# A change to a kernel

A Trainium2 kernel in raw Bass. Each change is traced through the code before it is run; then its result is given, and at the end why.

## The inputs

From the reference program:

~~~python
D_MODEL = 1024
BATCH = 1
SEQ = 256
DEPTH = 1
HEAD_DIM = 64
A_Q_HEADS = D_MODEL // HEAD_DIM
A_KV_HEADS = A_Q_HEADS // 4
A_HALF_WINDOW = 128
B_GROUPS = ((128, 1), (512, 4), (2048, 16))
B_HEADS_PER_GROUP = 4
B_N_HEADS = B_HEADS_PER_GROUP * len(B_GROUPS)
TOTAL_BIAS_HEADS = A_Q_HEADS + B_N_HEADS
N_BUCKETS = 32
MAX_DISTANCE = 1024
N_EXPERTS = 32
TOP_K = 4
D_FF = D_MODEL
SWIGLU_LIMIT = 7.0
SWIGLU_ALPHA = 1.702
EPS = 1e-5
NEG_INF = -1e30
A_Q_W = A_Q_HEADS * HEAD_DIM
A_KV_W = A_KV_HEADS * HEAD_DIM
B_QKV_W = B_N_HEADS * HEAD_DIM
B_OUT_W = B_HEADS_PER_GROUP * HEAD_DIM
IN_WIDTHS = (A_Q_W, A_KV_W, A_KV_W, B_QKV_W, B_QKV_W, B_QKV_W, D_MODEL, D_MODEL)
IN_WIDTH = sum(IN_WIDTHS)
kernel_name = "hybrid_gated_window_dilated_attn_moe"
_drawn_inputs = setup_inputs
def setup_inputs(seed: int = 0) -> dict:
    key = jax.random.key(seed)
    ks = jax.random.split(key, 20)
    nrm = jax.random.normal
    f32 = jnp.float32
    Ly = DEPTH
    return {
        "x": nrm(ks[0], (BATCH, SEQ, D_MODEL), f32),
        "norm_mix": 1.0 + 0.02 * nrm(ks[1], (Ly, D_MODEL), f32),
        "w_in": nrm(ks[2], (Ly, D_MODEL, IN_WIDTH), f32) * D_MODEL ** -0.5,
        "b_in": 0.02 * nrm(ks[3], (Ly, IN_WIDTH), f32),
        "sinks": 0.5 * nrm(ks[4], (Ly, A_Q_HEADS), f32),
        "rel_bias": 0.2 * nrm(ks[5], (N_BUCKETS, TOTAL_BIAS_HEADS), f32),
        "w_branch_a": nrm(ks[6], (Ly, A_Q_W, D_MODEL), f32) * A_Q_W ** -0.5,
        "w_branch_b": nrm(ks[7], (Ly, B_OUT_W, D_MODEL), f32) * B_OUT_W ** -0.5,
        "w_out": nrm(ks[8], (Ly, D_MODEL, D_MODEL), f32) * D_MODEL ** -0.5,
        "norm_ffn": 1.0 + 0.02 * nrm(ks[9], (Ly, D_MODEL), f32),
        "router_w": nrm(ks[10], (Ly, D_MODEL, N_EXPERTS), f32) * D_MODEL ** -0.5,
        "router_b": 0.01 * nrm(ks[11], (Ly, N_EXPERTS), f32),
        "w_gate": nrm(ks[12], (Ly, N_EXPERTS, D_MODEL, D_FF), f32) * D_MODEL ** -0.5,
        "b_gate": 0.01 * nrm(ks[13], (Ly, N_EXPERTS, D_FF), f32),
        "w_up": nrm(ks[14], (Ly, N_EXPERTS, D_MODEL, D_FF), f32) * D_MODEL ** -0.5,
        "b_up": 0.01 * nrm(ks[15], (Ly, N_EXPERTS, D_FF), f32),
        "w_down": nrm(ks[16], (Ly, N_EXPERTS, D_FF, D_MODEL), f32) * D_FF ** -0.5,
        "b_down": 0.01 * nrm(ks[17], (Ly, N_EXPERTS, D_MODEL), f32),
        "norm_final": 1.0 + 0.02 * nrm(ks[18], (D_MODEL,), f32),
    }
def setup_inputs(seed=0):
    import zlib
    import numpy as np
    out = dict(_drawn_inputs(seed))
    spreads = {}
    factors = {'sinks': 64.0,
     'b_gate': 25.131,
     'b_up': 36.86,
     'b_down': 24.117,
     'norm_final': 24.43,
     'norm_mix': 2.826,
     'router_b': 4.802}
    for name, (base, spread) in spreads.items():
        noise = np.random.default_rng([zlib.crc32(name.encode()), seed]).standard_normal(out[name].shape)
        drawn = base * np.exp(spread * noise) if base else spread * noise
        out[name] = __import__('jax').numpy.asarray(drawn.astype(out[name].dtype))
    for name, factor in factors.items():
        out[name] = (out[name] * factor).astype(out[name].dtype)
    return out
~~~

## The kernel

This version passes the check below. Parts that the changes do not touch are left out, as marked.

~~~python
from contextlib import ExitStack
import numpy as np
import concourse.bass as bass
from concourse import mybir
F32 = mybir.dt.float32
F32R = mybir.dt.float32r
I32 = mybir.dt.int32
ALU = mybir.AluOpType
ACT = mybir.ActivationFunctionType
AX = mybir.AxisListType
P = 128
BANK = 512
S, D = 256, 1024
TT = S // P
KC = D // P
DH = 64
QA, KVA = 16, 4
HB, NG = 4, 3
# ... lines 19 to 21 left out
NU = QA + HB * NG
BUCKETS, MAX_DISTANCE = 32, 1024
E, TOPK = 32, 4
CAP = 64
# ... lines 26 to 29 left out
T_QA, T_KA, T_VA, T_QB, T_KB, T_VB, T_GA, T_GB, T_END = np.cumsum(
    [0, QA * DH, KVA * DH, KVA * DH, HB * NG * DH, HB * NG * DH, HB * NG * DH, D, D]) // P
IN_WIDTH = int(T_END) * P
SLOT = 2 * D
PIECE = SLOT // KC
_QA, _KA, _VA, _QB, _KB, _VB, _GA, _GB, _WB = (int(t) * P // PIECE for t in (
    T_QA, T_KA, T_VA, T_QB, T_KB, T_VB, T_GA, T_GB, T_END))
ORDER = [*range(_QB, _GA), *range(_KA, _QB), *range(_QA, _KA), *range(_GA, _WB)]
Q_B, K_B, V_B, K_A, V_A, Q_A, GATE_A, GATE_B, W_B = *(ORDER.index(p) for p in (_QB, _KB, _VB, _KA, _VA, _QA, _GA, _GB)), _WB
# ... lines 39 to 45 stand in the diff
RING = 40 // ROWS
PASS_LOADS = E * LOADS
# ... lines 48 to 61 left out
def constants():
# ... lines 63 to 68 left out
    onehot = (t5_buckets(rel)[None, :] == np.arange(BUCKETS)[:, None]).astype(np.float32)
# ... lines 70 to 74 left out
def build(nc, io, out, scratch):
# ... lines 76 to 83 left out
    B_PAIRS = 2 * NG
# ... lines 85 to 97 left out
    def sem(name):
        return ctx.enter_context(nc.semaphore(name))
    def area(at):
        here = [at]
        def place(name, shape, dt=F32):
            t = nc.alloc_sbuf_tensor_at(name, shape, dt, offset=here[0])
            here[0] += -(-int(np.prod(shape[1:])) * 4 // 32) * 32
            return t
        return place, here
    with ctx:
        psum = ctx.enter_context(nc.psum_tensor("psum", [P, 8 * BANK], F32))
        def bank(i, n=1):
# ... lines 110 to 117 stand in the diff
        at_raw = here[0]
        raw = place("raw", [P, RAW, SLOT])
        x_sb = place("x_sb", [P, TT, D])
        at_pieces = here[0]
        pieces = place("pieces", [P, SPLIT, 2, SLOT], F32R)
        piece_hi, piece_lo = pieces[:, :, 0, :], pieces[:, :, 1, :]
        at_qk = here[0]
# ... lines 125 to 130 left out
        at_gates = here[0]
        gates = place("gates", [P, 2, KC, S])
        at_windows = here[0]
# ... lines 134 to 138 left out
        at_mixB_lo = here[0]
# ... lines 140 to 151 left out
        sinks = place("sinks_sb", [P, QA])
        minus_sinks = place("minus_sinks", [P, QA])
# ... lines 154 to 175 left out
        onehot = probs_flat[0:BUCKETS, 0:2 * S]
        table = probs_flat[0:NU, 2 * S:4 * S]
        rel_sb = probs_flat[0:BUCKETS, 4 * S:4 * S + NU]
        value_bias = gates[:, 1].rearrange("p c s -> p (c s)")[:, 0:(KVA + HB * NG) * DH]
        place, here = area(at_qk)
# ... lines 181 to 188 left out
        place, here = area(at_down_bias)
        down_bias = place("down_bias", [E, D])
        place, here = area(at_qk + 4 * D * 4)
# ... lines 192 to 196 left out
        place, here = area(at_windows)
# ... lines 198 to 203 left out
        place, here = area(at_mixB_lo)
        router = place("router", [P, KC, E])
        assert here[0] <= at_mixB_lo + 2 * S * 4
        place, here = area(at_merged)
# ... lines 208 to 212 left out
        at_xT = here[0]
# ... lines 214 to 217 left out
        assert here[0] <= at_merged + 2 * KC * S * 4
        h2T.append(nc.alloc_sbuf_tensor_at("h2T1", [P, KC, P], F32, offset=at_merged))
        squares = [nc.alloc_sbuf_tensor_at(f"squares{i}", [P, D], F32, offset=at) for i, at in enumerate((at_down_bias, at_xT))]
        def raw_place(p):
            return (p - (N_PIECES - RAW)) % RAW
        def split_place(p):
            return p % SPLIT
        at_slot += [at_qk, at_gates, at_raw, at_raw + 2 * SLOT * 4]
        at_slot += [at_pieces + split_place(N_PIECES - SPLIT + i) * 2 * SLOT * 4 for i in range(SPLIT)]
        at_slot = [at + i * ROWS * D * 4 for at in at_slot for i in range(4 // ROWS)]
        assert len(at_slot) == RING and at_qk + 4 * D * 4 <= at_h2
        slot = [nc.alloc_sbuf_tensor_at(f"slot{i}", [P, ROWS, D], F32, offset=at) for i, at in enumerate(at_slot)]
        gain_final = slot[RING // 5][:, 0, :]
        square_in, rows_in, table_in, gu_rows_in, sinks_in = (sem(n) for n in (
            "square_in", "rows_in", "table_in", "gu_rows_in", "sinks_in"))
        x_in = [sem(f"x_in{tt}") for tt in range(TT)]
# ... lines 234 to 239 stand in the diff
        h_done, columns_up, columns_done, table_up, table_done = (sem(n) for n in (
            "h_done", "columns_up", "columns_done", "table_up", "table_done"))
        gu_bias_up, gu_bias_done, hT_up, hT_hi_done, hT_lo_done = (sem(n) for n in (
            "gu_bias_up", "gu_bias_done", "hT_up", "hT_hi_done", "hT_lo_done"))
        table_out = sem("table_out")
        window_in = [sem(f"window_in{i}") for i in range(2)]
        qkv_copied, values_copied, keys_done, gate_copied = (sem(n) for n in (
            "qkv_copied", "values_copied", "keys_done", "gate_copied"))
        scores_up, logits_done, exps_done, norm_done = (sem(n) for n in (
            "scores_up", "logits_done", "exps_done", "norm_done"))
        turned_up, turned_copied, weighed = (sem(n) for n in ("turned_up", "turned_copied", "weighed"))
        gates_done, mix_hi_done, mix_lo_done, branch_b_up, branch_b_done = (sem(n) for n in (
            "gates_done", "mix_hi_done", "mix_lo_done", "branch_b_up", "branch_b_done"))
        products_done, sum_done, merged_hi_done, merged_lo_done = (sem(n) for n in (
            "products_done", "sum_done", "merged_hi_done", "merged_lo_done"))
        moe_in, gain_in, h2_left, h2_right, h2T_up, h2T_left, h2T_right, logits_up, shift_done, exp_done = (sem(n) for n in (
            "moe_in", "gain_in", "h2_left", "h2_right", "h2T_up", "h2T_left", "h2T_right", "logits_up", "shift_done",
            "exp_done"))
        router_done, above_done, edge_done, count_up = (sem(n) for n in (
            "router_done", "above_done", "edge_done", "count_up"))
        chosen_done, rank_up, passes_done, weight_done, weightT_up, weightT_done = (sem(n) for n in (
            "chosen_done", "rank_up", "passes_done", "weight_done", "weightT_up", "weightT_done"))
        slot_in = [sem(f"slot_in{i}") for i in range(RING)]
        last_in = [sem(f"last_in{i}") for i in range(2)]
        used = sem("used")
        first_used, early_in = sem("first_used"), sem("early_in")
        xT_half, gu_half = sem("xT_half"), sem("gu_half")
        gather_half = sem("gather_half")
        pick_done, spread_done, gather_up, xT_done, spreadT_up, spreadT_done = (sem(n) for n in (
            "pick_done", "spread_done", "gather_up", "xT_done", "spreadT_up", "spreadT_done"))
        gu_left, gu_right, guT_up, guT_done, gate_done, sig_done, up_done, gated_done, hidden_done, y_copied = (
            sem(n) for n in ("gu_left", "gu_right", "guT_up", "guT_done", "gate_done", "sig_done", "up_done",
                             "gated_done", "hidden_done", "y_copied"))
        y_up, result_done, y_out = sem("y_up"), sem("result_done"), sem("y_out")
        block = ctx.enter_context(nc.Block())
        def is_value(p):
# ... lines 276 to 281 stand in the diff
            return len(range(i, PASS_LOADS - 1, RING))
        def last_before(n):
            return max(range(n, PASS_LOADS, RING))
# ... lines 285 to 290 stand in the diff
            return windows[:, w % 2, i, iq * P:iq * P + S]
        def mixed(j):
            return (mixB_hi[:, j, :], mixB_lo[:, j, :]) if j < 2 else (mixA_hi[:, j - 2, :], mixA_lo[:, j - 2, :])
        def mix_bank(j):
            return bank(PV[j % 2])[:, 0:S]
        @block.sync
# ... lines 297 to 303 stand in the diff
                elif p == W_B:
                    src = io["w_branch_b"][0].rearrange("(c p) n -> p c n", p=P)
                elif p < W_OUT:
                    n0 = (p - W_A) * PIECE
                    src = io["w_branch_a"][0].rearrange("(c p) n -> p c n", p=P)[:, :, n0:n0 + PIECE]
                else:
                    src = io["w_out"][0].rearrange("(q c p) n -> q p c n", c=2, p=P)[p - W_OUT]
# ... lines 311 to 324 stand in the diff
            sp.dma_start(value_bias[:, KVA * DH:], io["b_in"][:, int(T_VB) * P:int(T_GA) * P].to_broadcast(
                [P, HB * NG * DH])).then_inc(sinks_in, 16)
            weights_of = [io[name][0].rearrange("e (h p c) n -> e h p (c n)", c=ROWS, p=P)
                          for name in ("w_gate", "w_up", "w_down")]
            def load(n, e, j=None):
                j = n % LOADS if j is None else j
                h, w = (j // 2, weights_of[j % 2]) if j < 2 * PARTS else (j - 2 * PARTS, weights_of[2])
                src = w[e, h] if isinstance(e, int) else w[bass.ds(e, 1), h].rearrange("o p n -> (o p) n")
                i, _ = place_of(n)
                sp.dma_start(slot[i][:, :, :].rearrange("p c n -> p (c n)"), src).then_inc(slot_in[i], 16)
            def load_turn(before, i, final=False):
# ... lines 336 to 343 left out
                for k, (e, j) in enumerate(LAST_TWO):
                    n = (HEAD + TURN_EXPERTS - 2) * LOADS + k
                    sp.wait_ge(used, before + i * TURN_LOADS + (n - RING + 1))
                    if k < len(LAST_TWO) - 1:
                        load(n, e, j)
                        continue
# ... lines 350 to 356 left out
                sp.dma_start(slot[n % RING][:, c, :], weights_of[2][n // LOADS, n % LOADS - 2 * PARTS].rearrange(
                    "p (c n) -> p c n", c=ROWS)[:, c, :]).then_inc(arrived, 16)
# ... lines 359 to 387 stand in the diff
            sp.wait_ge(x2_up, TT)
            load_tenth(9)
# ... lines 390 to 417 left out
            sp.dma_start(gain_final, io["norm_final"].unsqueeze(0).to_broadcast([P, D])).then_inc(gain_in, 16)
            for tt in range(TT):
                sp.wait_ge(result_done, tt + 1)
                sp.dma_start(out[0, tt * P:(tt + 1) * P, :], h2[:, tt, :]).then_inc(y_out, 16)
# ... lines 422 to 427 stand in the diff
                    pool.wait_ge(logits_done, w - 1)
                src = bass.AP(scratch.tensor, heads_of(w) * 2 * S, [[1, P], [2 * S, 2], [1, 3 * P]])
                pool.dma_start(windows[:, w % 2, :, :], src).then_inc(window_in[w % 2], 16)
# ... lines 431 to 434 left out
        def _(act):
            squared = [0]
            def root_of_sum(at):
                squared[0] += 1
                act.wait_ge(sumsq_done, squared[0])
                nc.scalar.activation(stats[:, at:at + 1], stats[:, at:at + 1], ACT.Sqrt, bias=eps[:, :],
                                     scale=1.0 / D).then_inc(root_done, 1)
            def split_hi(p):
                if p >= N_PIECES:
                    return
                act.wait_ge(raw_in[p % RAW], 16 * (p // RAW + 1))
                if p >= SPLIT:
                    act.wait_ge(piece_up, p - SPLIT + 1)
                nc.scalar.copy(piece_hi[:, p % SPLIT, :], raw[:, raw_place(p), :]).then_inc(hi_done, 1)
# ... lines 449 to 452 left out
            for tt in range(TT):
# ... lines 454 to 462 stand in the diff
                    act.wait_ge(hT_up, c // 2 + 1)
                g = int(T_END) + c
                nc.scalar.activation(hT_hi[:, c, :], bank(2 + c // 2)[:, (c % 2) * S:(c % 2 + 1) * S], ACT.Copy,
                                     scale=columns[:, g:g + 1]).then_inc(hT_hi_done, 1)
            for p in range(1, SPLIT):
                split_hi(p)
# ... lines 469 to 474 stand in the diff
                        g = 2 * (t - int(T_KA))
                        for half in range(2):
                            r = slice(half * DH, (half + 1) * DH)
                            last = nc.scalar.activation(kaT[r, g + half, :], src[r, k, :], ACT.Identity,
                                                        bias=columns[r, t:t + 1])
                    elif K_B <= p < V_B:
                        last = nc.scalar.activation(kbT[:, t - int(T_KB), :], src[:, k, :], ACT.Identity,
                                                    bias=columns[:, t:t + 1])
                    else:
                        dst = qbT[:, t - int(T_QB), ::-1] if p < K_B else qaT[:, t, ::-1]
                        last = nc.scalar.activation(dst, src[:, k, :], ACT.Identity, bias=columns[:, t:t + 1],
# ... lines 486 to 514 left out
            def gate(i):
                v = gates[:, i].rearrange("p f s -> p (f s)")
# ... lines 517 to 523 stand in the diff
                    copy_piece(p - 1)
                if 0 <= slot_no - 2 < N_PAIRS:
# ... lines 526 to 528 left out
                if p >= 1:
                    split_hi(p - 1 + SPLIT)
# ... lines 531 to 546 left out
            act.wait_ge(piece_up, W_B + 1)
# ... lines 548 to 552 left out
            split_hi(W_B + SPLIT)
            for m in range(W_OUT - W_A):
                act.wait_ge(sum_done, m + 1)
# ... lines 556 to 563 stand in the diff
                nc.scalar.copy(by_chunk(h2[:, tt, 0:BANK]), in_order(bank(Y + 2 * tt))).then_inc(h2_left, 1)
                act.wait_ge(h2_left, tt + 1)
# ... lines 566 to 631 left out
        def _(pe):
            mm, tr = nc.tensor.matmul, nc.tensor.transpose
            def mm3(o, a_hi, a_lo, b_hi, b_lo, first, last, **more):
                mm(o, a_hi, b_hi, start=first, stop=False, **more)
                mm(o, a_hi, b_lo, start=False, stop=False, **more)
                return mm(o, a_lo, b_hi, start=False, stop=last, **more)
# ... lines 638 to 641 left out
            for tt in range(TT):
                pe.wait_ge(h_done, tt + 1)
                for c in range(KC):
                    last = tr(bank(2 + c // 2)[:, (c % 2) * S + tt * P:(c % 2) * S + (tt + 1) * P],
                              h[:, tt, c * P:(c + 1) * P], ident)
                    if tt == TT - 1 and c % 2:
# ... lines 648 to 656 stand in the diff
                if p - 1 > GATE_A:
                    pe.wait_ge(gate_copied, p - 1 - GATE_A)
# ... lines 659 to 679 stand in the diff
                        else:
                            last = mm3(o, hi[:, c, r], lo[:, c, r], hT_hi[:, c, :], hT_lo[:, c, :], c == 0, c == KC - 1)
                last.then_inc(piece_up, 1)
            def scores(w):
# ... lines 684 to 688 left out
                if w >= B_PAIRS:
                    done = Q_A + (w - B_PAIRS) // 2 + 1
                    pe.wait_ge(qkv_copied, done - n_values(done))
                if w >= 1:
                    pe.wait_ge(logits_done, w)
                for iq in range(2):
                    for i in range(2):
                        r = slice(i * DH, (i + 1) * DH)
                        q, k = (qbT[r, t, :], kbT[r, t, :]) if w < B_PAIRS else (qaT[r, t, :], kaT[r, t // 2, :])
                        last = mm(bank(SCORE[i])[:, iq * S:(iq + 1) * S], q[:, iq * P:(iq + 1) * P], k,
# ... lines 699 to 710 left out
            def weigh(w):
# ... lines 712 to 716 left out
                first, final = (w % NG == 0, w % NG == NG - 1) if w < B_PAIRS else (True, True)
                for jt in range(TT):
                    for i in range(2):
# ... lines 720 to 724 left out
                            values = va[:, jt, kv * DH:(kv + 1) * DH]
                        last = mm(mix_bank(j)[i * DH:(i + 1) * DH, :], values, probsT[:, w % 2, i, jt, :],
# ... lines 727 to 736 stand in the diff
                if 0 <= slot_no - 1:
                    turn(slot_no - 1)
# ... lines 739 to 745 stand in the diff
            pe.wait_ge(mix_lo_done, 2)
            def branch_b(k):
                if k >= 2:
                    pe.wait_ge(gate_copied, N_GATE)
                for f in (2 * k, 2 * k + 1):
                    for c in range(2):
                        o = bank(BRANCH_B[k])[:, f % 2 * S:(f % 2 + 1) * S]
                        r = slice(f * P, (f + 1) * P)
                        last = mm3(o, hi[:, c, r], lo[:, c, r], mixB_hi[:, c, :], mixB_lo[:, c, :], c == 0, c == 1)
                last.then_inc(branch_b_up if k < 3 else piece_up, 1)
# ... lines 756 to 762 left out
            for m in range(W_OUT - W_A):
                hi, lo = parts(W_A + m, KC)
# ... lines 765 to 775 left out
                last.then_inc(piece_up, 1)
# ... lines 777 to 802 left out
            for m in range(N_PIECES - W_OUT):
                hi, lo = parts(W_OUT + m, 2)
# ... lines 805 to 817 left out
                if W_OUT + m < N_PIECES - 1:
                    last.then_inc(piece_up, 1)
# ... lines 820 to 829 left out
            mm(bank(RANKS[0])[:, 0:E], tri, chosen[:, 0, :], start=True, stop=True).then_inc(rank_up, 1)
# ... lines 831 to 834 left out
            mm(bank(RANKS[1])[:, 0:E], tri, at_edge[:, 1, :], start=False, stop=True).then_inc(rank_up, 1)
            pe.wait_ge(chosen_done, 2)
            mm(bank(COUNT)[:, 0:E], ones, chosen[:, 0, :], start=True, stop=False)
            mm(bank(COUNT)[:, 0:E], ones, chosen[:, 1, :], start=False, stop=True).then_inc(count_up, 1)
# ... lines 839 to 877 left out
            def gate_up(p, it, odd, pair, n0, later, y_before, gathers, first=False):
                for h in range(PARTS):
# ... lines 880 to 885 left out
                    for c, nb in inner:
# ... lines 887 to 890 left out
                        done = mm(bank(GU + nb)[CAP:P, :], x_k, up[:, c, cols], start=k == 0, stop=k == KC - 1)
                        if k == KC - 1 and nb == 0:
                            done.then_inc(gu_half, 1)
                        if first and k == ROWS // 2 - 1 and nb == 1:
                            done.then_inc(first_used, 1)
                    done.then_inc(used, 2)
# ... lines 897 to 899 left out
            def down_part(o, h, down, values, before_chunk):
                for c in range(ROWS):
                    k = h * ROWS + c
                    before_chunk(k)
                    for half in range(2):
                        done = mm(o[half * CAP:(half + 1) * CAP, :], values[:, k, :],
                                  down[:, c, half * BANK:(half + 1) * BANK], start=k == 0, stop=k == KC - 1)
                done.then_inc(used, 1)
# ... lines 908 to 978 left out
            with pe.Fori(0, n_passes) as p:
                for e in range(HEAD):
                    step(p, e, e * LOADS, 0, first=e == 0, bias=e == HEAD - 1)
# ... lines 982 to 994 left out
        def _(dve):
            v = nc.vector
            done = [0]
            def step(ins):
                done[0] += 1
                ins.then_inc(vec, 1)
                dve.wait_ge(vec, done[0])
            def inverse_rms(at, n):
                dve.wait_ge(root_done, n)
                step(v.reciprocal(stats[:, at:at + 1], stats[:, at:at + 1]))
# ... lines 1005 to 1011 stand in the diff
            v.memset(one[:, :], 1.0).then_inc(one_done, 1)
            for tt in range(TT):
                if tt == 1:
                    dve.wait_ge(columns_up, 1)
                    for t0, t1, scale in ((T_QA, T_KA, SCALE), (T_KA, T_QB, 1.0), (T_QB, T_KB, SCALE), (T_KB, T_END + KC, 1.0)):
                        r = slice(int(t0), int(t1))
                        last = v.tensor_scalar(columns[:, r], bank(COLUMNS)[:, r], scale, None, ALU.mult)
# ... lines 1019 to 1025 stand in the diff
                v.scalar_tensor_tensor(hT_lo[:, c, :], bank(2 + c // 2)[:, (c % 2) * S:(c % 2 + 1) * S],
                                       columns[:, g:g + 1], hT_hi[:, c, :].bitcast(F32), ALU.mult,
                                       ALU.subtract).then_inc(hT_lo_done, 1)
            def copy_gates(p):
                dve.wait_ge(piece_up, p + 1)
                for k in range(2):
                    t = 2 * ORDER[p] + k
                    f = t - int(T_GA)
                    last = v.tensor_scalar(gates[:, f // KC, f % KC, :], bank(PROJ[p % 2])[:, k * S:(k + 1) * S],
                                           columns[:, t:t + 1], None, ALU.add)
                last.then_inc(gate_copied, 1)
            def logits_of(w):
# ... lines 1038 to 1042 left out
                for i in range(2):
                    for iq in range(2):
                        c = 2 * i + iq
                        floor = 3.0e38 if w < B_PAIRS else minus_sinks[:, head + i:head + i + 1]
                        last = v.tensor_tensor_reduce(
                            probs[:, w % PROBS, i, iq, :], bank(SCORE[i])[:, iq * S:(iq + 1) * S], window(w, i, iq), -1.0,
                            floor, ALU.add, ALU.min, minus_peak[:, w, c:c + 1])
                if w >= B_PAIRS:
                    step(last)
                    sk = sinks[:, head:head + 2].unsqueeze(2).to_broadcast([P, 2, 2])
                    v.tensor_tensor(more[:, w, :].rearrange("p (i q) -> p i q", i=2), sk,
                                    minus_peak[:, w, :].rearrange("p (i q) -> p i q", i=2), ALU.add).then_inc(logits_done, 1)
                elif w % NG == NG - 1:
# ... lines 1056 to 1058 left out
                    v.tensor_tensor(more[:, own, :], both[:, 0:1, :].to_broadcast([P, NG, 4]), minus_peak[:, own, :],
                                    ALU.subtract).then_inc(logits_done, 1)
                else:
                    last.then_inc(logits_done, 1)
            def normalise(w):
                if w < B_PAIRS:
                    if w % NG == 0:
                        own = slice(w, w + NG)
                        dve.wait_ge(exps_done, w + NG)
                        step(v.tensor_tensor(total[:, :, :], den[:, own, :], more[:, own, :], ALU.mult))
                        step(v.tensor_reduce(both[:, 1, :], total[:, :, :].rearrange("p g c -> p c g"), AX.X, ALU.add))
                        step(v.reciprocal(both[:, 1, :], both[:, 1, :]))
                        step(v.tensor_tensor(ratio[:, own, :], more[:, own, :], both[:, 1:2, :].to_broadcast([P, NG, 4]),
                                             ALU.mult))
                else:
                    dve.wait_ge(exps_done, w + 1)
                    step(v.tensor_tensor(den[:, w, :], den[:, w, :], more[:, w, :], ALU.add))
                    step(v.reciprocal(ratio[:, w, :], den[:, w, :]))
                for i in range(2):
                    for iq in range(2):
                        c = 2 * i + iq
                        p = probs[:, w % PROBS, i, iq, :]
                        last = v.tensor_scalar(p, p, ratio[:, w, c:c + 1], None, ALU.mult)
                last.then_inc(norm_done, 1)
            def mix_lo(j):
                dve.wait_ge(mix_hi_done, j + 1)
                hi, lo = mixed(j)
                v.tensor_tensor(lo[:, ::-1], mix_bank(j), hi[:, ::-1].bitcast(F32), ALU.subtract).then_inc(mix_lo_done, 1)
            def mixes_after(w):
# ... lines 1088 to 1095 stand in the diff
                r0 = 0 if p == V_A else (1 + p - V_B) * PIECE
                dst = va[:, :, :] if p == V_A else vb[:, :, (p - V_B) * PIECE:(p - V_B + 1) * PIECE]
# ... lines 1098 to 1107 stand in the diff
                    copy_gates(p - 1)
                if 0 <= slot_no + 2 < N_PAIRS:
# ... lines 1110 to 1114 left out
                split_lo(p - 1 + SPLIT)
# ... lines 1116 to 1120 left out
            for k in range(4):
                if k < 3:
                    dve.wait_ge(branch_b_up, k + 1)
                else:
                    dve.wait_ge(piece_up, W_B + 1)
                g = gates[:, 1, 2 * k:2 * k + 2, :].rearrange("p f s -> p (f s)")
                v.tensor_tensor(g, g, bank(BRANCH_B[k]), ALU.mult).then_inc(branch_b_done, 1)
# ... lines 1128 to 1130 left out
            split_lo(W_B + SPLIT)
            dve.wait_ge(gates_done, 2)
            for m in range(W_OUT - W_A):
                dve.wait_ge(piece_up, W_A + m + 1)
# ... lines 1135 to 1137 left out
                v.tensor_tensor(products[:, m % 2, :], g[:, 0, :], bank(BRANCH_A[m % 2]), ALU.mult).then_inc(products_done, 1)
                dve.wait_ge(products_done, m + 1)
                dve.wait_ge(branch_b_done, 4)
                v.tensor_tensor(products[:, m % 2, :], products[:, m % 2, :], g[:, 1, :], ALU.add).then_inc(sum_done, 1)
                dve.wait_ge(sum_done, m + 1)
                dve.wait_ge(merged_hi_done, m + 1)
                v.tensor_tensor(mergedT_lo[:, 2 * m:2 * m + 2, :].rearrange("p c s -> p (c s)"), products[:, m % 2, :],
# ... lines 1145 to 1152 stand in the diff
            dve.wait_ge(moe_in, 48)
            v.tensor_tensor(router[:, :, :], router[:, :, :], gain_ffn[:, :].unsqueeze(2).to_broadcast([P, KC, E]),
                            ALU.mult).then_inc(router_done, 1)
            def copy_right(tt):
                dve.wait_ge(x2_up, tt + 1)
                v.tensor_copy(by_chunk(h2[:, tt, BANK:D]), in_order(bank(Y + 2 * tt + 1))).then_inc(h2_right, 1)
# ... lines 1159 to 1162 left out
            def first_choice(tt):
                inverse_rms(8 + tt, TT + tt + 1)
                dve.wait_ge(logits_up, tt + 1)
                step(v.scalar_tensor_tensor(logits[:, tt, :], bank(LOGITS[tt])[:, 0:E], stats[:, 8 + tt:9 + tt],
                                            router_bias[:, :], ALU.mult, ALU.add))
# ... lines 1168 to 1172 left out
                step(v.tensor_reduce(few[:, 2 + tt:3 + tt], above[:, tt, :], AX.X, ALU.add))
                v.tensor_scalar(few[:, tt:tt + 1], top8[:, tt, 0:1], -1.0, None, ALU.mult).then_inc(shift_done, 1)
                step(v.tensor_tensor_scan(running[:, tt, :], ones[:, 0:E], at_edge[:, tt, :], few[:, 2 + tt:3 + tt],
                                          ALU.mult, ALU.add))
            def final_choice(tt):
                v.scalar_tensor_tensor(at_edge[:, tt, :], running[:, tt, :], float(TOPK), at_edge[:, tt, :],
                                       ALU.is_le, ALU.mult).then_inc(edge_done, 1)
                dve.wait_ge(edge_done, tt + 1)
                v.tensor_tensor(chosen[:, tt, :], above[:, tt, :], at_edge[:, tt, :], ALU.add).then_inc(chosen_done, 1)
# ... lines 1182 to 1215 left out
            v.tensor_tensor(weights[:, :, :], weights[:, :, :], few[:, 4:4 + TT].unsqueeze(2).to_broadcast([P, TT, E]),
                            ALU.mult).then_inc(weight_done, 1)
# ... lines 1218 to 1225 left out
            with dve.Fori(0, n_passes) as p:
                def swiglu(it, e, gate_up_used, result):
                    dve.wait_ge(used, gate_up_used)
                    v.tensor_copy(by_chunk(gu[:, BANK:D]), in_order(bank(GU + 1))).then_inc(gu_right, 1)
                    for half in range(2):
# ... lines 1231 to 1233 left out
                        v.tensor_tensor(guT[:, f, :, :].rearrange("p c j s -> p (c j) s"),
                                        bank(GU + half).rearrange("p (k s) -> p k s", s=CAP),
                                        gu_bias[:, bass.ds(e, 1), f, :].rearrange("p o c j -> p (o c j)").unsqueeze(2)
                                        .to_broadcast([P, KC, CAP]), ALU.add).then_inc(guT_done, 1)
# ... lines 1238 to 1243 left out
                        v.scalar_tensor_tensor(hidden[:, f, :], hidden[:, f, :], 1.0, gate_c[:, f, :], ALU.add,
                                               ALU.mult).then_inc(gated_done, 1)
                        dve.wait_ge(gated_done, n)
                        dve.wait_ge(sig_done, n)
                        v.tensor_tensor(result[:, f, :], hidden[:, f, :], sig[:, f, :], ALU.mult).then_inc(hidden_done, 1)
# ... lines 1249 to 1274 left out
            for tt in range(TT):
                inverse_rms(16 + tt, 2 * TT + tt + 1)
                v.scalar_tensor_tensor(h2[:, tt, :], bank(Y + 2 * tt, 2), stats[:, 16 + tt:17 + tt], gain_final[:, :],
                                       ALU.mult, ALU.mult).then_inc(result_done, 1)
INPUTS = ["x", "norm_mix", "w_in", "b_in", "sinks", "rel_bias", "w_branch_a", "w_branch_b", "w_out", "norm_ffn",
          "router_w", "router_b", "w_gate", "b_gate", "w_up", "b_up", "w_down", "b_down", "norm_final"]
def kernel(**inputs):
# ... lines 1282 to 1287 left out
    for name, a in given.items():
        arrays[f"in_{name}"] = a
        io[name] = nc.dram_tensor(f"in_{name}", a.shape, mybir.dt.from_np(a.dtype), kind="ExternalInput").ap()
    out = nc.dram_tensor("out", (1, S, D), F32, kind="ExternalOutput").ap()
    scratch = nc.dram_tensor("bias_table", (NU, 2 * S), F32, kind="Internal").ap()
# ... lines 1293 to 1295 left out
~~~

## The check

Each version is built for the chip and then run in the instruction-level simulator with its race detector on. The run must end, and the outputs must be finite and agree with the reference within bounds. A version can fail by a data race, a semaphore race, a deadlock, NaN or inf, wrong values, a read of memory that it has not written, or a refusal by the build. The simulator fills memory that was never written with NaN and refuses most reads of bytes that still belong to an earlier tile.

## Change 1, to the kernel above

~~~diff
--- before.py
+++ after.py
@@ -39,7 +39,7 @@
 W_A = W_B + 1
 W_OUT = W_A + D // PIECE
 N_PIECES = W_OUT + D // PIECE
-RAW, SPLIT = 3, 2
+RAW, SPLIT = 3, 3
 ROWS = 4
 PARTS = KC // ROWS
 LOADS = 3 * PARTS
@@ -110,8 +110,8 @@
             return psum[:, i * BANK:(i + n) * BANK]
         base = -(-nc.sbuf_base // 64) * 64
         place, here = area(base)
-        at_slot = [here[0], here[0] + 4 * D * 4]
-        here[0] += 2 * 4 * D * 4
+        at_slot = [here[0]]
+        here[0] += 4 * D * 4
         at_slot.append(here[0])
         hT_hi = place("hT_hi", [P, KC, S], F32R)
         hT_lo = place("hT_lo", [P, KC, S], F32R)
@@ -234,6 +234,7 @@
         one_done = sem("one_done")
         raw_in = [sem(f"raw_in{i}") for i in range(RAW)]
         hi_done, lo_done, piece_up = sem("hi_done"), sem("lo_done"), sem("piece_up")
+        first_hi, first_lo = sem("first_hi"), sem("first_lo")
         down_bias_in = sem("down_bias_in")
         sumsq_done, vec, x2_up = sem("sumsq_done"), sem("vec"), sem("x2_up")
         root_done = sem("root_done")
@@ -276,6 +277,8 @@
             return V_B <= p < K_A or p == V_A
         def n_values(p):
             return sum(is_value(i) for i in range(p))
+        def split(p):
+            return (lo_done, p) if p else (first_lo, 1)
         def place_of(n):
             return n % RING, n // RING
         def arrivals(i):
@@ -285,6 +288,7 @@
         PROJ, SCORE, TURN, PV = (0, 1), (2, 3), (4, 5), (6, 7)
         BRANCH_B, BRANCH_A = (2, 3, 1, 0), (2, 3)
         GU_BIAS, COLUMNS, TABLE = 4, 6, 7
+        TABLE_PIECE = 2
         GU, GATHER, DOWN, Y = 0, 2, 3, 4
         LOGITS, RANKS, COUNT = (0, 1), (0, 2), 1
         def window(w, i, iq):
@@ -297,7 +301,7 @@
         def _(sp):
             def load_piece(p):
                 if p >= RAW:
-                    sp.wait_ge(lo_done, p - RAW + 1)
+                    sp.wait_ge(*split(p - RAW))
                 dst = raw[:, raw_place(p), :]
                 if p < W_B:
                     src = io["w_in"][0].rearrange("(c p) n -> p c n", p=P)[:, :, ORDER[p] * PIECE:(ORDER[p] + 1) * PIECE]
@@ -311,14 +315,16 @@
                 sp.dma_start(dst.rearrange("p (c n) -> p c n", c=src.shape[1]), src).then_inc(raw_in[p % RAW], 16)
             for tt in range(TT):
                 sp.dma_start(x_sb[:, tt, :], io["x"][0, tt * P:(tt + 1) * P, :]).then_inc(x_in[tt], 16)
+            load_piece(0)
             sp.dma_start(square[:, :, :], io["square"].rearrange("p (k n) -> p k n", k=4)).then_inc(square_in, 16)
             sp.dma_start(rows[0:int(T_END), :], io["b_in"][0].rearrange("(t n) -> t n", n=P)).then_inc(rows_in, 16)
             sp.dma_start(rows[int(T_END):, :], io["norm_mix"][0].rearrange("(t n) -> t n", n=P)).then_inc(rows_in, 16)
-            load_piece(0)
+            load_piece(1)
+            load_piece(2)
             sp.dma_start(rel_sb, io["rel_bias"]).then_inc(table_in, 16)
             sp.dma_start(onehot, io["onehot"]).then_inc(table_in, 16)
             sp.dma_start(table, io["mask"]).then_inc(table_in, 16)
-            load_piece(1)
+            load_piece(3)
             sp.dma_start(sinks[:, :], io["sinks"].to_broadcast([P, QA])).then_inc(sinks_in, 16)
             sp.dma_start(value_bias[:, 0:KVA * DH], io["b_in"][:, int(T_VA) * P:int(T_QB) * P].to_broadcast(
                 [P, KVA * DH])).then_inc(sinks_in, 16)
@@ -359,29 +365,28 @@
             def load_tenth(i):
                 for n in range(i * RING // 10, (i + 1) * RING // 10):
                     load(n, n // LOADS)
-            for p in range(2, 9):
+            for p in range(4, 9):
                 load_piece(p)
             load_tenth(0)
-            for p in range(9, 16):
-                load_piece(p)
-            load_tenth(1)
-            for p in range(16, N_PIECES - 4):
+            for p in range(9, N_PIECES - 4):
                 load_piece(p)
             sp.wait_ge(piece_up, W_B)
-            load_tenth(2)
+            load_tenth(1)
             load_piece(N_PIECES - 4)
             sp.wait_ge(weighed, N_PAIRS)
-            load_tenth(3)
+            load_tenth(2)
             for p in range(N_PIECES - 3, N_PIECES):
                 load_piece(p)
             sp.wait_ge(piece_up, W_OUT)
+            load_tenth(3)
+            sp.wait_ge(sum_done, W_OUT - W_A)
             load_tenth(4)
-            sp.wait_ge(sum_done, W_OUT - W_A)
+            sp.wait_ge(*split(N_PIECES - 2))
             load_tenth(5)
-            sp.wait_ge(lo_done, N_PIECES - 1)
+            sp.wait_ge(*split(N_PIECES - 1))
+            sp.wait_ge(piece_up, W_OUT + 1)
             load_tenth(6)
-            sp.wait_ge(lo_done, N_PIECES)
-            sp.wait_ge(piece_up, W_OUT + 1)
+            sp.wait_ge(piece_up, W_OUT + 2)
             load_tenth(7)
             sp.wait_ge(piece_up, W_OUT + 3)
             load_tenth(8)
@@ -422,6 +427,9 @@
             sp.wait_ge(y_out, 16 * TT)
         @block.gpsimd
         def _(pool):
+            pool.wait_ge(first_hi, 1)
+            nc.gpsimd.tensor_tensor(piece_lo[:, 0, :], raw[:, raw_place(0), :], piece_hi[:, 0, :].bitcast(F32),
+                                    ALU.subtract).then_inc(first_lo, 1)
             pool.wait_ge(table_out, 16)
             for w in range(N_PAIRS):
                 if w >= 2:
@@ -454,9 +462,7 @@
                 act.wait_ge(x_in[tt], 16)
                 nc.scalar.activation(h[:, tt, :], x_sb[:, tt, :], ACT.Square,
                                      accum_out=stats[:, tt:tt + 1]).then_inc(sumsq_done, 1)
-            for tt in range(TT):
                 root_of_sum(tt)
-            split_hi(0)
             act.wait_ge(columns_done, 1)
             for c in range(KC):
                 if c % 2 == 0:
@@ -469,6 +475,8 @@
             def copy_piece(p):
                 act.wait_ge(piece_up, p + 1)
                 src = bank(PROJ[p % 2]).rearrange("p (k s) -> p k s", k=2)
+                if p == 0:
+                    src = bank(PROJ[0], 2).rearrange("p (k s) -> p k s", k=2)[:, :, 0:S]
                 for k in range(2):
                     t = 2 * ORDER[p] + k
                     if p == K_A:
@@ -517,7 +525,7 @@
                 nc.scalar.activation(v, v, ACT.Sigmoid).then_inc(gates_done, 1)
             for p in range(W_B + 1):
                 slot_no = p - FIRST_SLOT
-                if p == 2:
+                if p == TABLE_PIECE + 2:
                     act.wait_ge(table_done, 1)
                     act.dma_start(scratch, table).then_inc(table_out, 16)
                 if 1 <= p <= GATE_A and not is_value(p - 1):
@@ -556,8 +564,7 @@
                 nc.scalar.copy(mergedT_hi[:, 2 * m:2 * m + 2, :].rearrange("p c s -> p (c s)"),
                                products[:, m % 2, :]).then_inc(merged_hi_done, 1)
                 split_hi(W_A + m + SPLIT)
-            for p in range(W_OUT + SPLIT, N_PIECES):
-                split_hi(p)
+            split_hi(N_PIECES - 1)
             load_table(1, ACT.Sqrt)
             for tt in range(TT):
                 act.wait_ge(x2_up, tt + 1)
@@ -648,9 +655,10 @@
                         last.then_inc(hT_up, 1)
             def project(p):
                 if p > 0:
-                    pe.wait_ge(lo_done, p + 1)
+                    pe.wait_ge(*split(p))
                 done = min(p - 1, GATE_A)
-                if p >= 2:
+                if p >= 1:
+                    done = max(done, 1)
                     pe.wait_ge(qkv_copied, done - n_values(done))
                 if n_values(done) > 0:
                     pe.wait_ge(values_copied, n_values(done))
@@ -659,21 +667,24 @@
                 hi = piece_hi[:, p % SPLIT, :].rearrange("p (c n) -> p c n", c=KC)
                 lo = piece_lo[:, p % SPLIT, :].rearrange("p (c n) -> p c n", c=KC)
                 values = is_value(p)
+                if p == 0:
+                    def term(w, x, first, last, x_done=None):
+                        for c in range(KC):
+                            if x_done is not None:
+                                pe.wait_ge(x_done, c + 1)
+                            for k in range(2):
+                                done = mm(bank(PROJ[k])[:, 0:S], w[:, c, k * P:(k + 1) * P], x[:, c, :],
+                                          start=first and c == 0, stop=last and c == KC - 1)
+                        return done
+                    pe.wait_ge(first_hi, 1)
+                    term(hi, hT_hi, True, False, hT_hi_done)
+                    term(hi, hT_lo, False, False, hT_lo_done)
+                    pe.wait_ge(*split(0))
+                    term(lo, hT_hi, False, True).then_inc(piece_up, 1)
+                    return
                 for k in range(2):
                     o = bank(PROJ[p % 2])[:, k * S:(k + 1) * S]
                     r = slice(k * P, (k + 1) * P)
-                    if p == 0 and k == 0:
-                        pe.wait_ge(hi_done, 1)
-                        for c in range(KC):
-                            pe.wait_ge(hT_hi_done, c + 1)
-                            mm(o, hi[:, c, r], hT_hi[:, c, :], start=c == 0, stop=False)
-                        pe.wait_ge(lo_done, 1)
-                        for c in range(KC):
-                            mm(o, lo[:, c, r], hT_hi[:, c, :], start=False, stop=False)
-                        for c in range(KC):
-                            pe.wait_ge(hT_lo_done, c + 1)
-                            mm(o, hi[:, c, r], hT_lo[:, c, :], start=False, stop=c == KC - 1)
-                        continue
                     for c in range(KC):
                         if values:
                             last = mm3(o, hT_hi[:, c, r], hT_lo[:, c, r], hi[:, c, :], lo[:, c, :], c == 0, c == KC - 1)
@@ -727,10 +738,11 @@
                                   start=first and jt == 0, stop=final and jt == TT - 1)
                 last.then_inc(weighed, 1)
             project(0)
-            pe.wait_ge(table_in, 48)
-            mm(bank(TABLE)[0:NU, :], rel_sb, onehot, start=True, stop=True).then_inc(table_up, 1)
             for p in range(1, W_B):
                 project(p)
+                if p == TABLE_PIECE:
+                    pe.wait_ge(table_in, 48)
+                    mm(bank(TABLE)[0:NU, :], rel_sb, onehot, start=True, stop=True).then_inc(table_up, 1)
                 slot_no = p - FIRST_SLOT
                 if 0 <= slot_no + 3 < N_PAIRS:
                     scores(slot_no + 3)
@@ -739,7 +751,7 @@
                 if 0 <= slot_no - 2:
                     weigh(slot_no - 2)
             def parts(p, c):
-                pe.wait_ge(lo_done, p + 1)
+                pe.wait_ge(*split(p))
                 return (piece_hi[:, p % SPLIT, :].rearrange("p (c n) -> p c n", c=c),
                         piece_lo[:, p % SPLIT, :].rearrange("p (c n) -> p c n", c=c))
             hi, lo = parts(W_B, 2)
@@ -1005,7 +1017,7 @@
             def split_lo(p):
                 if p >= N_PIECES:
                     return
-                dve.wait_ge(hi_done, p + 1)
+                dve.wait_ge(hi_done, p)
                 v.tensor_tensor(piece_lo[:, p % SPLIT, :], raw[:, raw_place(p), :],
                                 piece_hi[:, p % SPLIT, :].bitcast(F32), ALU.subtract).then_inc(lo_done, 1)
             v.memset(eps[:, :], EPS)
@@ -1019,7 +1031,8 @@
                     last.then_inc(columns_done, 1)
                 inverse_rms(tt, tt + 1)
                 v.tensor_scalar(h[:, tt, :], x_sb[:, tt, :], stats[:, tt:tt + 1], None, ALU.mult).then_inc(h_done, 1)
-            split_lo(0)
+            dve.wait_ge(raw_in[0], 16)
+            v.tensor_copy(piece_hi[:, 0, :], raw[:, raw_place(0), :]).then_inc(first_hi, 1)
             for c in range(KC):
                 dve.wait_ge(hT_hi_done, 2 * (c // 2) + 2)
                 g = int(T_END) + c
@@ -1088,8 +1101,6 @@
                 return [j for j in range(MIXED) if mixed_by(j) == w + 1]
             for p in range(1, SPLIT):
                 split_lo(p)
-            dve.wait_ge(table_up, 1)
-            v.tensor_tensor(table, table, bank(TABLE)[0:NU, :], ALU.add).then_inc(table_done, 1)
             def copy_values(p):
                 dve.wait_ge(sinks_in, 48)
                 dve.wait_ge(piece_up, p + 1)
@@ -1098,10 +1109,14 @@
                 v.tensor_tensor(dst, bank(PROJ[p % 2]).rearrange("p (k s) -> p k s", k=2),
                                 value_bias[:, r0:r0 + PIECE].unsqueeze(1).to_broadcast([P, TT, PIECE]),
                                 ALU.add).then_inc(values_copied, 1)
-            dve.wait_ge(sinks_in, 48)
-            v.tensor_scalar(minus_sinks[:, :], sinks[:, :], -1.0, None, ALU.mult)
             for p in range(1, W_B + 1):
                 slot_no = p - FIRST_SLOT
+                if p == TABLE_PIECE + 1:
+                    dve.wait_ge(table_up, 1)
+                    v.tensor_tensor(table, table, bank(TABLE)[0:NU, :], ALU.add).then_inc(table_done, 1)
+                if p == TABLE_PIECE + 2:
+                    dve.wait_ge(sinks_in, 48)
+                    v.tensor_scalar(minus_sinks[:, :], sinks[:, :], -1.0, None, ALU.mult)
                 if is_value(p - 1):
                     copy_values(p - 1)
                 if p - 1 >= GATE_A:
@@ -1145,8 +1160,7 @@
                                 mergedT_hi[:, 2 * m:2 * m + 2, :].bitcast(F32).rearrange("p c s -> p (c s)"),
                                 ALU.subtract).then_inc(merged_lo_done, 1)
                 split_lo(W_A + m + SPLIT)
-            for p in range(W_OUT + SPLIT, N_PIECES):
-                split_lo(p)
+            split_lo(N_PIECES - 1)
             v.memset(rank[:, :, :], FAR)
             for p in range(1, PASSES):
                 v.memset(limits[:, p - 1:p], float(CAP * p))
~~~

### Trace

**Step 1. Hunks in order.**
- Constants: `SPLIT` 2 to 3.
- Space: one free ring slot goes; `pieces` gains a place.
- Semaphores: `first_hi` and `first_lo` are new. `split(p)` gives `(lo_done, p)`, or `(first_lo, 1)` for piece 0. `TABLE_PIECE = 2`.
- SP: `load_piece` waits `split(p - RAW)`. Pieces 0 to 3 load early, and the tenths shift.
- Pool: computes `piece_lo` of piece 0.
- ACT: `root_of_sum(tt)` joins the square loop, `split_hi(0)` goes, `copy_piece(0)` reads two banks, the table store moves to p=4, and the last split becomes `split_hi(N_PIECES - 1)`.
- PE: piece 0 uses banks 0 and 1 in three terms; the TABLE matmul follows `project(2)`; lo waits go through `split`.
- DVE: `split_lo` waits `hi_done, p`. It copies `piece_hi` of piece 0. Table add moves to p=3, `minus_sinks` to p=4.

**Step 2. Space.** The removed slot is 4·1024·4 = 16384 bytes. A piece place is 2·2048·4 = 16384 bytes. `at_qk` and everything after it keep their addresses. The list had 2+1+4+2 = 9 printed entries and now has 1+1+4+3 = 9; `len(at_slot) == RING` (10) held before, so one entry stands in an omitted line and the count still holds. `at_raw + 2 * SLOT * 4` still covers raw place 2 plus `x_sb` (8192+8192).

**Step 3. Piece numbers.** `IN_WIDTH` is 5888, so `W_B` = 23, `W_A` = 24, `W_OUT` = 28, `N_PIECES` = 32. `Q_B` is 0 to 2, `K_B` 3 to 5, `V_B` 6 to 8, `K_A` 9, `V_A` 10, `Q_A` 11 to 14, gates 15 to 22.

**Step 4. Do the hi/lo counts fit?** ACT splits 1 and 2 first, then `split_hi(p - 1 + SPLIT)` for p=1..23 gives 3..25, then 26, then m=0..3 gives 27..30, then 31. DVE repeats the list. Each piece from 1 is split once, so piece p brings `hi_done` and `lo_done` to p. `split_lo` waits `hi_done, p`, and the final `lo_done` is 31, which `split(N_PIECES - 1)` asks for. No printed wait asks for 32.

**Step 5. Reuse of split places.** Piece 3 takes place 0; ACT waits `piece_up` ≥ 1. PE raised it after waiting `first_hi` and `split(0)`, so the DVE copy, the Pool read and write, and the matmul reads all precede it. DVE's `split_lo(3)` follows through `hi_done` 3. Middle: piece 14 waits `piece_up` 12, which covers piece 11 in the same place. Last: piece 31 waits `piece_up` 29, covering piece 28. This closes.

**Step 6. Reuse of raw places.** Piece 3 overwrites piece 0's raw place. `load_piece(3)` waits `first_lo` ≥ 1; Pool finished reading, and it had waited on DVE's `first_hi`. Can DVE's `wait_ge(raw_in[0], 16)` be met by piece 3's increments? That DMA is issued only after `first_lo`, hence after this wait. ACT's first wait on `raw_in[0]` is 32, for piece 3. Piece 4 waits `lo_done` 1. The Trainium skill's DMA page makes a full 16 the landing signal, and each wait here has its full count.

**Step 7. Start-up deadlock?** SP stops at `load_piece(3)` until `first_lo`. That needs DVE past `columns_up`, which depends on `square` and `rows`, both issued earlier. Pieces 1, 2 and the table inputs are also issued. The sinks loads follow, but DVE wants `sinks_in` only at p=4. ACT's splits of 1 and 2 need no `piece_up`. No cycle.

**Step 8. Norm loop.** `root_of_sum(0)` waits `sumsq_done` 1, the next 2. DVE may write `h[:, 0]` while ACT squares into `h[:, 1]`: disjoint bytes, and disjoint `stats` columns. The `eps` wait was not between the square and the first root in the old text, so it lies in the omitted lines before the loop and still comes first.

**Step 9. `project(0)`.** Each of banks 0 and 1 gets `start` only at c=0 of the first term, and `stop` at c=7 of the third. The groups are in separate banks, so neither start clears the other's written bits. Terms are hi·hi, hi·hT_lo and lo·hT_hi, as `mm3` has. `copy_piece(0)` views 1024 columns as k=2 by 512 and takes 0:256: right. Could `project(1)` overwrite bank 1 early? `done = max(0, 1)` = 1 and `n_values(1)` = 0, so it waits `qkv_copied` 1. `project(2)` waits 1, `project(3)` waits 2.

**Step 10. New operands.** Pool's `tensor_tensor` reads and writes SBUF only, fp32 with an F32R output, the form DVE's split already uses. DVE's `tensor_copy` writes F32R from fp32, rounding as ACT's copy did; lo takes the remainder whichever rounding applies. The Trainium skill does not forbid either.

**Step 11. Table.** PE writes bank 7 after `project(2)`, which needs `lo_done` 2 (split before DVE's loop). DVE adds at p=3, and its earlier splits 3 and 4 depend only on `piece_up` 1 and 2. ACT stores at p=4 after `table_done`; its work at p=3 needs `piece_up` 3 at most. Pool's window loads wait `table_out`. The first PV use of bank 7 is behind logits, which are behind the windows. The tables share bytes with `probs`; the logits write follows the windows, so the table store has read them. `FIRST_SLOT` and the window wait in `logits_of` stand in omitted, untouched lines.

**Step 12. `minus_sinks`.** It is read from w=6 on, which needs Q_A (piece 11); the write is at p=4, with increment-and-wait steps of DVE between. `value_bias` is first read at p=7, behind `sinks_in` 48.

**Step 13. Tenths.** Taking the omitted entry between hT and qk, as the old wait order implies: 1 is hT after `piece_up` 23; 2 after `weighed`; 3 is qk after `piece_up` 28; 4 is gates after `sum_done` 4; 5 is raw places 0 and 1 (pieces 29 and 30) after `lo_done` 30; 6 is raw place 2 and `x_sb` after `lo_done` 31 and `piece_up` 29; 7 holds piece 29, waits `piece_up` 30; 8 holds piece 30, waits 31; 9 holds piece 31, waits `x2_up`. Every region has the wait for its last reader. `gain_final` keeps slot index 2, so its waits by index still match its new address.

**Step 14. Late loads.** SP issues up to 27 on `lo_done` 24, reached at p=22 with `piece_up` 22, before it waits for 23. `load_piece(28)` needs `lo_done` 25, from p=23. ACT needs raw 28 only at m=1. No loop forms.

**Step 15. Weighing.** No fault was found on the printed lines. The riskiest new access is the overwrite of piece 0's raw place and of split place 0, with three engines handling piece 0; `sp.wait_ge(*split(p - RAW))` and PE's `pe.wait_ge(*split(0))` close it. What remains is an omitted line using the old `lo_done` count or a slot position. The forecast is a pass.

Verdict before the run: it passes the check (chance of passing: 85 in 100).

### Result

The version passed the check.

## Why change 1 passed

A near version failed with a semaphore race:

~~~text
SemaphoreRace: Activation (I-1439) increments semaphore 111:hi_done from 1 to 2 and is not ordered after PE (I-1962)'s wait for it >= 1, which can be met by DVE (I-6324) (incremented it to 1) and also by this update: on hardware the wait may pass after either.
~~~

From that version to this one (the hunks that bear on the fault; 5 others are left out):

~~~diff
--- before.py
+++ after.py
@@ -235,4 +235,5 @@
         raw_in = [sem(f"raw_in{i}") for i in range(RAW)]
         hi_done, lo_done, piece_up = sem("hi_done"), sem("lo_done"), sem("piece_up")
+        first_hi, first_lo = sem("first_hi"), sem("first_lo")
         down_bias_in = sem("down_bias_in")
         sumsq_done, vec, x2_up = sem("sumsq_done"), sem("vec"), sem("x2_up")
@@ -277,4 +278,6 @@
         def n_values(p):
             return sum(is_value(i) for i in range(p))
+        def split(p):
+            return (lo_done, p) if p else (first_lo, 1)
         def place_of(n):
             return n % RING, n // RING
@@ -425,7 +428,7 @@
         @block.gpsimd
         def _(pool):
-            pool.wait_ge(hi_done, 1)
+            pool.wait_ge(first_hi, 1)
             nc.gpsimd.tensor_tensor(piece_lo[:, 0, :], raw[:, raw_place(0), :], piece_hi[:, 0, :].bitcast(F32),
-                                    ALU.subtract).then_inc(lo_done, 1)
+                                    ALU.subtract).then_inc(first_lo, 1)
             pool.wait_ge(table_out, 16)
             for w in range(N_PAIRS):
@@ -674,8 +677,8 @@
                                           start=first and c == 0, stop=last and c == KC - 1)
                         return done
-                    pe.wait_ge(hi_done, 1)
+                    pe.wait_ge(first_hi, 1)
                     term(hi, hT_hi, True, False, hT_hi_done)
                     term(hi, hT_lo, False, False, hT_lo_done)
-                    pe.wait_ge(lo_done, 1)
+                    pe.wait_ge(*split(0))
                     term(lo, hT_hi, False, True).then_inc(piece_up, 1)
                     return
@@ -1015,5 +1018,5 @@
                 if p >= N_PIECES:
                     return
-                dve.wait_ge(hi_done, p + 1)
+                dve.wait_ge(hi_done, p)
                 v.tensor_tensor(piece_lo[:, p % SPLIT, :], raw[:, raw_place(p), :],
                                 piece_hi[:, p % SPLIT, :].bitcast(F32), ALU.subtract).then_inc(lo_done, 1)
@@ -1030,5 +1033,5 @@
                 v.tensor_scalar(h[:, tt, :], x_sb[:, tt, :], stats[:, tt:tt + 1], None, ALU.mult).then_inc(h_done, 1)
             dve.wait_ge(raw_in[0], 16)
-            v.tensor_copy(piece_hi[:, 0, :], raw[:, raw_place(0), :]).then_inc(hi_done, 1)
+            v.tensor_copy(piece_hi[:, 0, :], raw[:, raw_place(0), :]).then_inc(first_hi, 1)
             for c in range(KC):
                 dve.wait_ge(hT_hi_done, 2 * (c // 2) + 2)
~~~

Piece 0 is no longer split as the others are, hi half by Activation and lo half by DVE: DVE makes its hi half and Pool its lo half. Activation makes the hi half of piece 1, and `split_hi(1)` waits only for `raw_in[1]`, since `if p >= SPLIT` skips the `piece_up` wait. Nothing orders that copy after PE's first wait or after DVE's copy.

In the near version both copies incremented `hi_done`, and PE asked `pe.wait_ge(hi_done, 1)`. The message names that case: DVE raised it to 1, Activation raised it from 1 to 2, and either could meet PE's wait. Had Activation come first, PE could have read `piece_hi[:, 0, :]` before DVE wrote it (not run).

Here `v.tensor_copy(piece_hi[:, 0, :], ...).then_inc(first_hi, 1)` is the only increment of `first_hi`, and PE and Pool both wait on it. Pool alone increments `first_lo`. So `hi_done` belongs to Activation and `lo_done` to DVE, each in piece order from 1. The counts follow: `dve.wait_ge(hi_done, p)` and `(lo_done, p) if p else (first_lo, 1)`. The rule, taken from the message, is that an unordered later increment must not be able to meet a wait meant for another.

On a chip. No chip run of this version is shown, and a pass in the simulator leaves that open.

The trace in hindsight. The forecast was right. Step 4 decided most: each piece from 1 is split once, which "brings `hi_done` and `lo_done` to p", the last being 31. Step 7 printed the dangerous fact, that the splits of 1 and 2 "need no piece_up", but used it only against deadlock. The trace put the same-semaphore question to `raw_in[0]` in step 6, never to `hi_done`, and step 15 named the reuse of place 0 as the riskiest access. The separation by `first_hi` was listed in step 1 and not tested as protection. Steps 2, 8, 11 and 13 rest partly on left-out lines: the tenth slot entry, the wait for `eps`, the window wait and the slot order. The pass settles these in the simulator only.

To carry over. When one item of a counted series moves to another engine, check for each wait whether the other engine's next increment could meet it first; if nothing orders the two increments, look for a semaphore of its own and for every count lowered to match.
